# A change to a kernel

A Trainium2 kernel in raw Bass. Each change is traced through the code before it is run; then its result is given, and at the end why.

## The inputs

From the reference program:

~~~python
D_MODEL = 1024
BATCH = 1
SEQ = 512
DEPTH = 1
LRU_WIDTH = D_MODEL // 2
LRU_HEADS = 8
LRU_HEAD_DIM = LRU_WIDTH // LRU_HEADS
CONV_WIDTH = 4
LRU_C = 8.0
POOL_WIDTH = D_MODEL // 2
POOL_WINDOWS = (2, 4, 8, 16)
POOL_GROUPS = len(POOL_WINDOWS)
POOL_GROUP_DIM = POOL_WIDTH // POOL_GROUPS
MIX_WIDTH = LRU_WIDTH + POOL_WIDTH
IN_WIDTH = 2 * LRU_WIDTH + POOL_WIDTH
N_EXPERTS = 32
TOP_K = 4
D_EXPERT = D_MODEL
SWIGLU_LIMIT = 7.0
SWIGLU_ALPHA = 1.702
EXPERT_BLOCK = 256
NORM_EPS = 1e-6
kernel_name = "hybrid_rglru_pool_moe_adaln"
_drawn_inputs = setup_inputs
def setup_inputs(seed: int = 0) -> dict:
    key = jax.random.key(seed)
    ks = jax.random.split(key, 28)
    f32 = jnp.float32
    nrm = lambda k, shape, s: jax.random.normal(k, shape, f32) * s
    gain = lambda k: 1.0 + 0.05 * jax.random.normal(k, (DEPTH, D_MODEL), f32)
    u = jax.random.uniform(ks[13], (DEPTH, LRU_WIDTH), f32, minval=0.9, maxval=0.999)
    p = u ** (1.0 / LRU_C)
    lru_lambda = jnp.log(p) - jnp.log1p(-p)
    return {
        "x": nrm(ks[0], (BATCH, SEQ, D_MODEL), 1.0),
        "c": nrm(ks[1], (BATCH, D_MODEL), 1.0),
        "w_ada": nrm(ks[2], (DEPTH, D_MODEL, 6 * D_MODEL), D_MODEL ** -0.5),
        "b_ada": nrm(ks[3], (DEPTH, 6 * D_MODEL), 0.02),
        "norm_mix_pre": gain(ks[4]),
        "norm_mix_post": gain(ks[5]),
        "w_in": nrm(ks[6], (DEPTH, D_MODEL, IN_WIDTH), D_MODEL ** -0.5),
        "conv_w": nrm(ks[7], (DEPTH, CONV_WIDTH, LRU_WIDTH), CONV_WIDTH ** -0.5),
        "conv_b": nrm(ks[8], (DEPTH, LRU_WIDTH), 0.02),
        "gate_a_w": nrm(ks[9], (DEPTH, LRU_HEADS, LRU_HEAD_DIM, LRU_HEAD_DIM), LRU_HEAD_DIM ** -0.5),
        "gate_a_b": nrm(ks[10], (DEPTH, LRU_WIDTH), 0.02),
        "gate_x_w": nrm(ks[11], (DEPTH, LRU_HEADS, LRU_HEAD_DIM, LRU_HEAD_DIM), LRU_HEAD_DIM ** -0.5),
        "gate_x_b": nrm(ks[12], (DEPTH, LRU_WIDTH), 0.02),
        "lru_lambda": lru_lambda,
        "pool_w": nrm(ks[14], (DEPTH, POOL_GROUPS, POOL_GROUP_DIM, POOL_GROUP_DIM), POOL_GROUP_DIM ** -0.5),
        "pool_b": nrm(ks[15], (DEPTH, POOL_WIDTH), 0.02),
        "pool_scale": 1.0 + 0.05 * jax.random.normal(ks[16], (DEPTH, POOL_WIDTH), f32),
        "w_out": nrm(ks[17], (DEPTH, MIX_WIDTH, D_MODEL), MIX_WIDTH ** -0.5),
        "norm_ffn_pre": gain(ks[18]),
        "norm_ffn_post": gain(ks[19]),
        "router_w": nrm(ks[20], (DEPTH, D_MODEL, N_EXPERTS), D_MODEL ** -0.5),
        "router_b": nrm(ks[21], (DEPTH, N_EXPERTS), 0.01),
        "expert_w1": nrm(ks[22], (DEPTH, N_EXPERTS, D_MODEL, 2 * D_EXPERT), D_MODEL ** -0.5),
        "expert_b1": nrm(ks[23], (DEPTH, N_EXPERTS, 2 * D_EXPERT), 0.02),
        "expert_w2": nrm(ks[24], (DEPTH, N_EXPERTS, D_EXPERT, D_MODEL), D_EXPERT ** -0.5),
        "expert_b2": nrm(ks[25], (DEPTH, N_EXPERTS, D_MODEL), 0.02),
    }
def setup_inputs(seed=0):
    import zlib
    import numpy as np
    out = dict(_drawn_inputs(seed))
    spreads = {}
    factors = {'gate_a_b': 5.559,
     'gate_x_b': 4.89,
     'pool_b': 3.29,
     'router_b': 3.249,
     'expert_b1': 5.988,
     'expert_b2': 8.0}
    for name, (base, spread) in spreads.items():
        noise = np.random.default_rng([zlib.crc32(name.encode()), seed]).standard_normal(out[name].shape)
        drawn = base * np.exp(spread * noise) if base else spread * noise
        out[name] = __import__('jax').numpy.asarray(drawn.astype(out[name].dtype))
    for name, factor in factors.items():
        out[name] = (out[name] * factor).astype(out[name].dtype)
    return out
~~~

## The kernel

This version passes the check below. Parts that the changes do not touch are left out, as marked.

~~~python
import concourse.bass as bass
from concourse import mybir
from contextlib import ExitStack
def hybrid_layer(nc, x, c, w_ada, b_ada, norm_mix_pre, norm_mix_post, w_in, conv_w, conv_b, gate_a_w, gate_a_b,
                 gate_x_w, gate_x_b, lru_lambda, pool_w, pool_b, pool_scale, w_out, norm_ffn_pre, norm_ffn_post,
                 router_w, router_b, expert_w1, expert_b1, expert_w2, expert_b2, out):
    fp32, i32, u32 = mybir.dt.float32, mybir.dt.int32, mybir.dt.uint32
    ALU, ACT, AX = mybir.AluOpType, mybir.ActivationFunctionType, mybir.AxisListType
    P = 128
    T, D = x.shape[1], x.shape[2]
    TT = T // P
    KT = D // P
    E, F2 = expert_w1.shape[1], expert_w1.shape[3]
    F = F2 // 2
    TOPK = 4
    FT = w_in.shape[2] // P // 3
    CONV = conv_w.shape[1]
    LRU_C, EPS, LIMIT, ALPHA = 8.0, 1e-6, 7.0, 1.702
    J = 4
    H = 32
    QW = D // J
    QM = QW // P
    UW = F2 // J
    N2 = 2
    HW = D // N2
    YP = N2 * H
    STEPS_MAX = T * TOPK // (2 * H) + E
    NQ = 2 * STEPS_MAX + 4
    EMPTY = 1 << 20
    PADC, PADP = CONV - 1, 15
    h_rows = nc.dram_tensor("h_rows", (T * J, QW), fp32).ap()
    y_rows = nc.dram_tensor("y_rows", (T * TOPK * N2, HW), fp32).ap()
# ... lines 33 to 40 left out
    with ctx:
        def sb(name, shape, dt=fp32):
            return ctx.enter_context(nc.sbuf_tensor(name, shape, dt))
        def sem(name):
            return ctx.enter_context(nc.semaphore(name))
        def sems(name, n):
            return [sem(f"{name}{i}") for i in range(n)]
        W1 = sb("W1", [P, 2, KT, F2])
        W2 = sb("W2", [P, KT, D])
        OV = sb("OV", [P, 6656])
        x1 = sb("x1", [P, TT, D])
        gate_f_bc = sb("gate_f_bc", [P, D])
        ident = sb("ident", [P, P])
        ones = sb("ones", [P, P])
        gates = sb("gates", [P, TT, TOPK])
        src_cur = sb("src_cur", [P, 2], i32)
        dst_cur = [sb("dst_cur_a", [YP, 1], i32), sb("dst_cur_b", [YP, 1], i32)]
        stat = sb("stat", [P, 8, TT])
# ... lines 59 to 61 left out
            def take(*shape):
                n = 1
                for size in shape:
                    n *= size
                v = area[:, at[0]:at[0] + n]
                at[0] += n
                assert at[0] <= area.shape[1], (at[0], area.shape)
                if len(shape) > 1:
                    names = "abcd"[:len(shape)]
                    v = v.rearrange(f"p ({' '.join(names)}) -> p {' '.join(names)}", **dict(zip(names, shape)))
                return v
            return take
        def flat(v):
            return v.rearrange("p a b -> p (a b)")
        HALF = KT // 2
        A_lo, A_hi = flat(W1[:, 0, 0:HALF, :]), flat(W1[:, 0, HALF:KT, :])
        B_lo, B_hi = flat(W1[:, 1, 0:HALF, :]), flat(W1[:, 1, HALF:KT, :])
        ADA_RING, AK = 3, 2
# ... lines 80 to 110 left out
        B_HI = B_hi.shape[1]
# ... lines 112 to 114 left out
        TK = TT * TOPK
        take = carver(B_hi)
        slot_val = take(TK, NQ)
        hot_t = take(TK, P)
# ... lines 119 to 127 left out
        iota_t = take(P)
# ... lines 129 to 139 left out
        tk_f = take(4, TK)
        tk_i = take(3, TK).bitcast(i32)
# ... lines 142 to 158 left out
        counts = OV[0:1, 6656 - 4 * E:6656].rearrange("p (a e) -> p a e", a=4).bitcast(i32)
        y_all = carver(flat(W1[:, 0, :, :]))(TT, TOPK, D)
        fin = carver(B_lo)(TT, D)
        fin_junk = carver(B_hi)(D)
        bank = [ctx.enter_context(nc.psum_tensor(f"bank{i}", [P, 512], fp32)) for i in range(8)]
        R = 4
# ... lines 165 to 178 left out
        vec_in = sem("vec_in")
# ... lines 180 to 213 left out
        bc_ok = sem("bc_ok")
        x1_ok = sem("x1_ok")
        x1_sq = sem("x1_sq")
        hn_ok = sem("hn_ok")
        h_stored = sems("h_stored", 2)
        route_const = sem("route_const")
        sel_ok = sem("sel_ok")
        rank_ok = sem("rank_ok")
        top_ok = sem("top_ok")
        top_exp = sem("top_exp")
        counts_ok = sem("counts_ok")
        slots_ok = sem("slots_ok")
        table_ok = sem("table_ok")
        idx_ok = sem("idx_ok")
        ms_ok = sem("ms_ok")
        rms_ok = sem("rms_ok")
        m2_ok = sem("m2_ok")
        root_ok = sem("root_ok")
        apart_n = sem("apart_n")
        dve_chain = sem("dve_chain")
        act_chain = sem("act_chain")
        pool_chain = sem("pool_chain")
        w1_in = [sems(f"w1_in{s}_", KT) for s in range(2)]
        w2_in = sems("w2_in", 2)
        bias_in = sems("bias_in", 2)
# ... lines 239 to 259 left out
        y_in = sems("y_in", TT)
        y_first = sem("y_first")
        f_sum = sem("f_sum")
        f_sq = sem("f_sq")
        out_ok = sem("out_ok")
        out_stored = sem("out_stored")
        f_chain = sem("f_chain")
        COL = {name: CONV * FT + n * FT for n, name in enumerate(
# ... lines 268 to 270 left out
        GELU = 2.0 * (2.0 / 3.141592653589793) ** 0.5
        def u_parts(hf):
            return u_sb[:, hf, :].rearrange("p (n two) -> p n two", two=2)
        def col(name, f):
            return cols[:, COL[name] + f:COL[name] + f + 1]
        def flat3(v):
            return v.rearrange("p a b c -> p (a b c)")
        block = ctx.enter_context(nc.Block())
        def apart(engine):
            engine.sem_inc(apart_n, 1)
        def linker(engine, chain):
            n = [0]
            def link(instruction):
                n[0] += 1
                instruction.then_inc(chain, 1)
                engine.wait_ge(chain, n[0])
            return link
        def load_w1(sp, e, slot, k):
            sp.dma_start(W1[:, slot, k, :], w1_v[bass.ds(e, 1), :, k, :].rearrange("e p n -> p (e n)"))\
                .then_inc(w1_in[slot][k], 16)
        W2_halves = W2[:, :, :].rearrange("p (a k) n -> p a k n", a=2)
        def load_w2(engine, e, c, experts=w2_v):
            for a in range(2):
                k = a * HALF + 2 * c
                src = experts[bass.ds(e, 1), :, k:k + 2, :].rearrange("e p k n -> p (e k) n")
                engine.dma_start(W2_halves[:, a, 2 * c:2 * c + 2, :], src).then_inc(w2_in[c], 16)
        def load_bias(sp, e, slot):
            for j in range(J):
                sp.dma_start(b1_bc[H * j:H * j + H, slot, :], expert_b1[0, bass.ds(e, 1), UW * j:UW * j + UW]
                             .to_broadcast([H, UW])).then_inc(bias_in[slot], 16)
            for n in range(N2):
                sp.dma_start(b2_bc[H * n:H * n + H, slot, :], expert_b2[0, bass.ds(e, 1), HW * n:HW * n + HW]
                             .to_broadcast([H, HW])).then_inc(bias_in[slot], 16)
        BIAS_INC = (J + N2) * 16
        @block.sync
        def _(sp):
            for i in range(TT):
                sp.dma_start(x1[:, i, :], x[0, i * P:(i + 1) * P, :]).then_inc(x_in[i], 16)
            def load_ada(n):
                v, kk = n // (KT // AK), n % (KT // AK)
                if n >= ADA_RING:
                    sp.wait_ge(ada_used, n - ADA_RING + 1)
                sp.dma_start(ada_ring[:, n % ADA_RING, :, :],
                             w_ada_v[:, kk * AK:(kk + 1) * AK, v * D:(v + 1) * D]).then_inc(ada_in[n % ADA_RING], 16)
            def load_win(part, slot):
                sp.dma_start(win_ring[:, slot, :, :], w_in_v[:, :, part * FT * P:(part + 1) * FT * P])\
                    .then_inc(win_in[slot], 16)
            PIECES = KT // AK
            for n in range(2 * PIECES):
                load_ada(n)
            load_win(0, 0)
            load_win(2, 1)
            for n in range(2 * PIECES, 3 * PIECES):
                load_ada(n)
            sp.wait_ge(prod, number["xa", FT - 1] + 1)
            load_win(1, 0)
            sp.dma_start(W2[:, :, :], w_out_v).then_inc(wout_in, 16)
            for n in range(3 * PIECES, 6 * PIECES):
                load_ada(n)
            sp.wait_ge(evac, number["pool", FT - 1] + 1)
            sp.wait_ge(ada_used, 6 * PIECES)
# ... lines 332 to 397 left out
            for i in range(TT):
                sp.dma_start(y_all[:, i, :, :].rearrange("p k d -> p (k d)"), y_load[i * P:(i + 1) * P, :])\
                    .then_inc(y_in[i], 16)
            for i in range(TT):
                sp.wait_ge(out_ok, i + 1)
                sp.dma_start(out[0, i * P:(i + 1) * P, :], fin[:, i, :]).then_inc(out_stored, 16)
            sp.wait_ge(out_stored, 16 * TT)
        @block.gpsimd
        def _(pool):
            link = linker(pool, pool_chain)
            link(nc.gpsimd.memset(ident[:, :], 0.0))
            nc.gpsimd.affine_select(out=ident[:, :], in_=ident[:, :], compare_op=ALU.not_equal, fill=1.0, base=0,
                                    pattern=[[-1, P]], channel_multiplier=1).then_inc(ident_ok, 1)
            nc.gpsimd.memset(ones[:, :], 1.0).then_inc(ident_ok, 1)
            for j in range(J):
                part = slice(H * j, H * j + H)
                src = b_ada[0:1, :].rearrange("a (v q c) -> a q v c", v=6, q=J)[:, j, :, :]
                pool.dma_start(ada_rows[part, :, :], src.to_broadcast([H, 6, QW])).then_inc(rows_in, 16)
                for g, gain in enumerate((norm_mix_pre, norm_mix_post, norm_ffn_pre, norm_ffn_post)):
                    pool.dma_start(gain_rows[part, g, :], gain[0:1, QW * j:QW * j + QW].to_broadcast([H, QW]))\
# ... lines 418 to 425 left out
            pool.dma_start(router_sb, router_w[0].rearrange("(k p) e -> p k e", p=P)).then_inc(router_in, 16)
            pool.dma_start(router_bias[:, :], router_b[0:1, :].to_broadcast([P, E])).then_inc(router_in, 16)
            nc.gpsimd.memset(xb_pad[:, :, 0:PADP], 0.0).then_inc(pads_ok, 1)
            nc.gpsimd.iota(inv_count, [[1, PADP + 1]], base=1, channel_multiplier=0,
                           allow_small_or_imprecise_dtypes=True).then_inc(window_ok, 1)
            pool.wait_ge(pool_const, 1)
            L = T + PADP
            for g in range(FT):
# ... lines 434 to 443 left out
                link(nc.gpsimd.tensor_tensor(p_out[:, 0:w - 1], cur[:, PADP:PADP + w - 1], inv_count[:, 0:w - 1], ALU.mult))
                nc.gpsimd.tensor_tensor(p_out, p_out, xb, ALU.subtract).then_inc(pool_ok, 1)
                pool.wait_ge(pool_ok, g + 1)
            pool.wait_ge(bc_ps, 4)
            IMP = dict(allow_small_or_imprecise_dtypes=True)
            nc.gpsimd.iota(iota_q, [[1, NQ]], base=0, channel_multiplier=0, **IMP).then_inc(route_const, 1)
            nc.gpsimd.iota(iota_t, [[0, J], [1, H]], base=0, channel_multiplier=0, **IMP).then_inc(route_const, 1)
            nc.gpsimd.iota(iota_e, [[1, E]], base=0, channel_multiplier=0, **IMP).then_inc(route_const, 1)
            nc.gpsimd.iota(tok_no, [[P * TOPK, TT], [1, TOPK]], base=1, channel_multiplier=TOPK, **IMP)\
                .then_inc(route_const, 1)
            link(nc.gpsimd.memset(upper, 1.0))
            nc.gpsimd.affine_select(out=upper, in_=upper, compare_op=ALU.is_gt, fill=0.0, base=0,
                                    pattern=[[1, P]], channel_multiplier=-1).then_inc(route_const, 1)
            for i in range(TT):
                pool.wait_ge(hn_ok, i + 1)
                pool.dma_start(h_store[i * P:(i + 1) * P, :], hn[:, i % 2, :]).then_inc(h_stored[i % 2], 16)
            for s in range(2):
                pool.wait_ge(h_stored[s], 16 * TT // 2)
            pool.wait_ge(idx_ok, 1)
            link(nc.gpsimd.memset(xg[0], 0.0))
            link(nc.gpsimd.memset(xg[1], 0.0))
            def gather(step):
                nc.gpsimd.tensor_copy(src_cur[:, :].rearrange("p (a b) -> p a b", a=1), idx[:, 0, bass.ds(step, 1), :])\
                    .then_inc(src_ok, 1)
                pool.wait_ge(src_ok, step + 1)
                apart(pool)
                for hf in range(2):
                    pool.indirect_dma_start(xg[hf], None, h_rows, bass.IndirectOffsetOnAxis(ap=src_cur[:, hf:hf + 1], axis=0),
                                            bounds_check=T * J - 1, oob_is_err=False).then_inc(xg_in, 16)
            def scatter(hf, n, step):
                pool.wait_ge(y_ok[hf], n + 1)
                nc.gpsimd.tensor_copy(dst_cur[hf][:, :].rearrange("p (a b) -> p a b", a=1),
                                      idx[0:YP, 1, bass.ds(step, 1), hf:hf + 1]).then_inc(dst_ok[hf], 1)
                pool.wait_ge(dst_ok[hf], n + 1)
                apart(pool)
                pool.indirect_dma_start(y_rows, bass.IndirectOffsetOnAxis(ap=dst_cur[hf][:, 0:1], axis=0), y_sb[hf], None,
                                        bounds_check=T * TOPK * N2 - 1, oob_is_err=False).then_inc(y_stored[hf], 16)
            NOTHING = NQ // 2 - 1
            for hf in range(2):
                nc.gpsimd.memset(y_sb[hf], 0.0).then_inc(y_ok[hf], 1)
            scatter(1, 0, NOTHING)
            gather(0)
# ... lines 486 to 491 left out
            def scatter_before():
                s = pool.snap(step, min_val=0, max_val=STEPS_MAX)
                at = pool.snap(before, min_val=0, max_val=NOTHING)
                scatter(0, s, at)
                with pool.If(pool.snap(before_halves, min_val=0, max_val=T // H) > 1):
                    n = pool.snap(full, min_val=0, max_val=STEPS_MAX)
                    at = pool.snap(before, min_val=0, max_val=NOTHING)
                    scatter(1, n + 1, at)
                    pool.reg_add(full, full, 1)
# ... lines 501 to 522 left out
        def _(act):
# ... lines 524 to 530 left out
            for at, v in vecs:
                act.dma_start(vec_rows[at:at + v.shape[0], :], v).then_inc(vec_in, 16)
            for i in range(TT):
                act.wait_ge(x_in[i], 16)
                nc.scalar.activation(hT[:, 2 * i:2 * i + 2, :].rearrange("p a b -> p (a b)"), x1[:, i, :], ACT.Square,
                                     accum_out=stat[:, 0, i:i + 1]).then_inc(x_sq, 1)
            roots = [0]
            def root(v):
                roots[0] += 1
                act.wait_ge(ms_ok, roots[0])
                nc.scalar.activation(v, v, ACT.Sqrt).then_inc(rms_ok, 1)
# ... lines 542 to 545 left out
            act.wait_ge(lam_abs_ok, 1)
            nc.scalar.activation(lru_c[:, 1, :], lru_c[:, 0, :], ACT.Exp, scale=-1.0).then_inc(lam_exp_ok, 1)
            def take_out(what):
                n = number[what]
                act.wait_ge(prod, n + 1)
                return bank[n % R]
            act.wait_ge(mod_col_ok, 1)
            act.wait_ge(x_sq, TT)
            for k in range(KT):
                ps = take_out(("xT", k))
                nc.scalar.activation(hT[:, k, :], ps[:, :], ACT.Identity, bias=mod_col[:, 0, k // QM, k % QM:k % QM + 1],
                                     scale=mod_col[:, 1, k // QM, k % QM:k % QM + 1]).then_inc(evac, 1)
            for f in range(FT):
                ps = take_out(("xa", f))
                if f >= 2:
                    act.wait_ge(conv_ok, f - 1)
                nc.scalar.activation(xa_pad[:, f % 2, PADC:], ps[:, :], ACT.Copy).then_inc(evac, 1)
            act.wait_ge(pads_ok, 1)
            for f in range(FT):
                ps = take_out(("xb", f))
                if f >= 2:
                    act.wait_ge(pool_ok, f - 1)
                nc.scalar.activation(xb_pad[:, f % 2, PADP:], ps[:, :], ACT.Copy).then_inc(evac, 1)
            act.wait_ge(lru_c_ok, 1)
            for f in range(FT):
# ... lines 571 to 578 left out
                act.wait_ge(evac, number["i", f] + 1)
                nc.scalar.activation(decay[:, f % 2, :], rgate, ACT.Exp, scale=lru_c[:, 5, f:f + 1]).then_inc(lru_in, 1)
                nc.scalar.activation(decay2[:, f % 2, :], rgate, ACT.Exp, scale=lru_c[:, 6, f:f + 1]).then_inc(lru_in, 1)
                nc.scalar.activation(tanh_m[:, f % 2, :], rgate, ACT.Tanh, scale=lru_c[:, 7, f:f + 1]).then_inc(lru_in, 1)
                act.wait_ge(m2_ok, f + 1)
                nc.scalar.activation(tanh_m[:, f % 2, :], tanh_m[:, f % 2, :], ACT.Sqrt).then_inc(root_ok, 1)
                ps = take_out(("ga", f))
                if f >= 2:
                    act.wait_ge(gel_ok, f - 1)
                nc.scalar.activation(ga[:, f % 2, :], ps[:, :], ACT.Copy).then_inc(evac, 1)
                if f >= 1:
                    act.wait_ge(gel_in, f)
                    nc.scalar.activation(gel, gel, ACT.Sigmoid, scale=GELU).then_inc(gel_sig, 1)
            act.wait_ge(gel_in, FT)
            nc.scalar.activation(gel, gel, ACT.Sigmoid, scale=GELU).then_inc(gel_sig, 1)
            for f in range(FT):
                ps = take_out(("pool", f))
                nc.scalar.activation(catT[:, FT + f, :], ps[:, :], ACT.Identity, bias=pool_pb[:, f:f + 1],
                                     scale=col("pool_scale", f)).then_inc(evac, 1)
            bc_to = [bc[:, 0, :], bc[:, 1, :], bc[:, 2, :], gate_f_bc[:, :]]
            act.wait_ge(gel_ok, FT)
# ... lines 600 to 605 left out
            def x1_square(i):
                act.wait_ge(x1_ok, i + 1)
                nc.scalar.activation(junk, x1[:, i, :], ACT.Square, accum_out=stat[:, 5, i:i + 1]).then_inc(x1_sq, 1)
                act.wait_ge(x1_sq, i + 1)
                root(stat[:, 6, i:i + 1])
            for what in order[number["mix", 0, 0]:]:
                ps = take_out(what)
                i = what[1]
                if what[0] == "mix":
# ... lines 615 to 617 left out
                    link(nc.scalar.activation(junk[:, 0:512], ps[:, :], ACT.Square, accum_out=stat[:, 2 + n, i:i + 1]))
                    nc.scalar.activation(mixb[:, i % 2, n * 512:(n + 1) * 512], ps[:, :], ACT.Copy).then_inc(evac, 1)
                    if n == 1:
                        root(stat[:, 4, i:i + 1])
                        if i == 0:
                            x1_square(i)
                elif what[0] == "hT":
                    n = what[2]
                    nc.scalar.activation(h2T[:, i % 2, n * HALF:(n + 1) * HALF, :].rearrange("p a b -> p (a b)"), ps[:, :],
                                         ACT.Copy).then_inc(evac, 1)
                    if n == 1 and i + 1 < TT:
                        x1_square(i + 1)
                else:
                    nc.scalar.activation(logits[:, i, :], ps[:, 0:E], ACT.Copy).then_inc(evac, 1)
            act.wait_ge(top_ok, 1)
            nc.scalar.activation(top_e, top_d, ACT.Exp).then_inc(top_exp, 1)
            act.preload_act_table(ACT.Sigmoid)
            def take_xT(s):
                act.wait_ge(xT_ps, s + 1)
                nc.scalar.activation(flat3(xT), bank[2][:, :], ACT.Copy).then_inc(xT_ok, 1)
            def sigmoid(hf, n):
                act.wait_ge(glu_ok[hf], n + 1)
                nc.scalar.activation(act_g[:, hf, :], u_parts(hf)[:, :, 0], ACT.Sigmoid, scale=ALPHA).then_inc(sig_ok[hf], 1)
            def take_gT(hf, n):
                act.wait_ge(gT_ps[hf], n + 1)
                nc.scalar.activation(flat(gT[:, hf, :, :]), gT_bank[hf][:, 0:QW], ACT.Copy).then_inc(gT_ok[hf], 1)
            take_xT(0)
            act.wait_ge(counts_ok, 4)
            step, full = act.alloc_register("act_step"), act.alloc_register("act_full")
            act.reg_mov(step, 0)
            act.reg_mov(full, 0)
            def expert(e):
                n_steps = act.value_load(counts[0:1, 0, bass.ds(e, 1)], min_val=0, max_val=T // (2 * H))
                n_halves = act.value_load(counts[0:1, 1, bass.ds(e, 1)], min_val=0, max_val=T // H)
                with act.If(n_steps > 0):
                    with act.Fori(0, n_steps) as k:
                        s = act.snap(step, min_val=0, max_val=STEPS_MAX)
                        n = act.snap(full, min_val=0, max_val=STEPS_MAX)
                        sigmoid(0, s)
                        take_gT(0, s)
                        with act.If(2 * k + 1 < n_halves):
                            sigmoid(1, n)
                        take_xT(s + 1)
                        with act.If(2 * k + 1 < n_halves):
                            take_gT(1, n)
                            act.reg_add(full, full, 1)
                        act.reg_add(step, step, 1)
                act.nop()
            landed = act.alloc_register("act_landed")
            act.reg_mov(landed, 32)
            with act.Fori(0, E - 1) as e:
                expert(e)
                load = act.value_load(counts[0:1, 3, bass.ds(e + 1, 1)], min_val=0, max_val=16)
                with act.If(load > 0):
                    s = act.snap(step, min_val=0, max_val=STEPS_MAX)
                    value = act.snap(landed, min_val=32, max_val=32 * E)
                    for piece in range(2):
                        act.wait_ge(w2_used, 2 * s + (piece + 1))
                        apart(act)
                        act.wait_ge(w2_in[piece], value)
                        apart(act)
                        load_w2(act, e, piece, w2_v[1:E])
                    act.reg_add(landed, landed, 32)
                act.nop()
            expert(E - 1)
            for i in range(TT):
                act.wait_ge(y_in[i], 16)
                nc.scalar.activation(fin[:, i, :], y_all[:, i, 0, :], ACT.Copy, scale=gates[:, i, 0:1]).then_inc(y_first, 1)
            for i in range(TT):
                act.wait_ge(f_sum, i + 1)
                nc.scalar.activation(fin_junk, fin[:, i, :], ACT.Square, accum_out=stat[:, 0, i:i + 1]).then_inc(f_sq, 1)
                act.wait_ge(f_sq, i + 1)
                root(stat[:, 1, i:i + 1])
        @block.vector
        def _(dve):
            link = linker(dve, dve_chain)
            TS, STT, TTo = nc.vector.tensor_scalar, nc.vector.scalar_tensor_tensor, nc.vector.tensor_tensor
            link(nc.vector.memset(xa_pad[:, :, 0:PADC], 0.0))
            rms_n = [0]
            def rstd(dst, src, link=link):
                rms_n[0] += 1
                TS(dst, src, 1.0 / D, EPS, ALU.mult, ALU.add).then_inc(ms_ok, 1)
                dve.wait_ge(rms_ok, rms_n[0])
                link(nc.vector.reciprocal(dst, dst))
            for i in range(TT):
                dve.wait_ge(x_sq, i + 1)
                rstd(stat[:, 1, i:i + 1], stat[:, 0, i:i + 1])
                TS(xn[:, i, :], x1[:, i, :], stat[:, 1, i:i + 1], None, ALU.mult).then_inc(xn_ok, 1)
            dve.wait_ge(vecT_ok, 1)
            nc.vector.tensor_copy(cols, bank[7][:, 0:48]).then_inc(cols_ok, 1)
            dve.wait_ge(cols_ok, 1)
            lam = cols[:, COL["lru_lambda"]:COL["lru_lambda"] + FT]
            STT(lru_c[:, 0, :], lam, -1.0, lam, ALU.mult, ALU.max).then_inc(lam_abs_ok, 1)
            dve.wait_ge(c_sig_ok, 1)
            link(TTo(c_sig, c_sig, c_col, ALU.mult))
            nc.vector.tensor_copy(c_rep, c_sig.unsqueeze(2).to_broadcast([P, KT, H])).then_inc(c_ok, 1)
            dve.wait_ge(lam_exp_ok, 1)
            z, q, q2, p = lru_c[:, 1, :], lru_c[:, 2, :], lru_c[:, 3, :], lru_c[:, 4, :]
# ... lines 716 to 730 left out
            dve.wait_ge(window_ok, 1)
            nc.vector.reciprocal(inv_count, inv_count).then_inc(pool_const, 1)
            def mod_vector(v):
                row = ada_rows[:, v, :]
# ... lines 735 to 743 left out
                if v in (1, 4):
                    STT(row, row, 1.0, g, ALU.add, ALU.mult).then_inc(mod_row, 1)
                else:
                    TTo(row, row, g, ALU.mult).then_inc(mod_row, 1)
# ... lines 748 to 758 left out
            for f in range(FT):
                dve.wait_ge(evac, number["xa", f] + 1)
                y = conv_x[:, f, :]
                for k in range(CONV):
# ... lines 763 to 768 left out
                    else:
                        STT(y, src, w, y, ALU.mult, ALU.add).then_inc(conv_ok, 1)
            dve.wait_ge(conv_ok, FT)
            def gelu_end(f):
                dve.wait_ge(gel_sig, f + 1)
                link(TTo(gel, gel, ga[:, f % 2, :], ALU.mult))
                TTo(catT[:, f, :], catT[:, f, :], gel, ALU.mult).then_inc(gel_ok, 1)
            for f in range(FT):
                mod_vector(2 + f)
                dve.wait_ge(lru_in, 3 * f + 3)
                th, b = tanh_m[:, f % 2, :], igate[:, f % 2, :]
                STT(th, decay2[:, f % 2, :], 1.0, th, ALU.add, ALU.mult).then_inc(m2_ok, 1)
                link(TTo(b, b, conv_x[:, f, :], ALU.mult))
                dve.wait_ge(root_ok, f + 1)
# ... lines 783 to 796 left out
            for i in range(TT):
# ... lines 798 to 803 left out
                link(STT(m, m, stat[:, 4, i:i + 1], bc[:, 0, :], ALU.mult, ALU.mult))
                TTo(x1[:, i, :], x1[:, i, :], m, ALU.add).then_inc(x1_ok, 1)
                dve.wait_ge(x1_ok, i + 1)
                dve.wait_ge(x1_sq, i + 1)
# ... lines 808 to 817 left out
            dve.wait_ge(hn_ok, TT)
            def over(v, axis, *shape):
                return v.unsqueeze(axis).to_broadcast(list(shape))
            for j in range(J):
# ... lines 822 to 832 left out
            TTo(sel, sel, hot_e[:, :, 3, :], ALU.add).then_inc(sel_ok, 1)
            TTo(top_d, top[:, :, 0:TOPK], top[:, :, 0:1].to_broadcast([P, TT, TOPK]), ALU.subtract).then_inc(top_ok, 1)
            dve.wait_ge(top_exp, 1)
            link(nc.vector.reduce_sum(top_d[:, :, 0], top_e, axis=AX.X))
# ... lines 837 to 843 left out
            link(TS(exp_i[:, 0, :], exp_i[:, 1, :], 1, None, ALU.arith_shift_right))
            nc.vector.tensor_copy(counts[0:1, 0, :], exp_i[0:1, 2, :]).then_inc(counts_ok, 1)
            nc.vector.tensor_copy(counts[0:1, 1, :], exp_i[0:1, 1, :]).then_inc(counts_ok, 1)
            nc.vector.tensor_copy(counts[0:1, 2, :], exp_i[0:1, 0, :]).then_inc(counts_ok, 1)
            link(TS(exp_f[:, 0, :], exp_i[:, 2, :], 1.0, 16.0, ALU.min, ALU.mult))
            link(nc.vector.memset(exp_f[:, 0, 0:1], 16.0))
            link(nc.vector.tensor_copy(counts[0:1, 3, :], exp_f[0:1, 0, :]))
            dve.sem_inc(counts_ok, 1)
            link(nc.vector.tensor_copy(exp_f[:, 0, :], exp_i[:, 2, :]))
            link(nc.vector.tensor_tensor_scan(exp_f[:, 1, :], ones[:, 0:E], exp_f[:, 0, :], 0.0, ALU.mult, ALU.add))
            link(TTo(exp_f[:, 2, :], exp_f[:, 1, :], exp_f[:, 0, :], ALU.subtract))
            link(TS(exp_f[:, 3, :], exp_f[:, 2, :], float(2 * H), None, ALU.mult))
            link(TTo(slot_e, bank[4][:, 0:TT * E].rearrange("p (i e) -> p i e", i=TT), over(exp_f[:, 3, :], 1, P, TT, E),
                     ALU.add))
            link(TTo(route_tmp.rearrange("p (i k) e -> p i k e", i=TT), hot_e, over(slot_e, 2, P, TT, TOPK, E), ALU.mult))
            link(nc.vector.reduce_sum(tk_f[:, 1, :], route_tmp, axis=AX.X))
            link(nc.vector.tensor_copy(tk_i[:, 0, :], tk_f[:, 1, :]))
            link(TS(tk_i[:, 1, :], tk_i[:, 0, :], 5, None, ALU.arith_shift_right))
            link(TS(tk_i[:, 2, :], tk_i[:, 0, :], H - 1, None, ALU.bitwise_and))
            link(nc.vector.tensor_copy(tk_f[:, 2:4, :], tk_i[:, 1:3, :]))
            link(TTo(hot_t, over(iota_t, 1, P, TK, P), over(tk_f[:, 3, :], 2, P, TK, P), ALU.is_equal))
            link(TTo(slot_val, over(iota_q, 1, P, TK, NQ), over(tk_f[:, 2, :], 2, P, TK, NQ), ALU.is_equal))
            TTo(slot_val, slot_val, over(tok_no, 2, P, TK, NQ), ALU.mult).then_inc(slots_ok, 1)
            dve.wait_ge(table_ok, 1)
            tab = bank[6][:, 0:NQ]
            link(TS(idx_n, tab, -1.0, None, ALU.add))
            link(TS(idx_e, tab, 0.0, float(EMPTY), ALU.is_equal, ALU.mult))
            link(TS(idx_n, idx_n, -TOPK, None, ALU.bitwise_and))
            link(TS(idx_f[:, 1, :], tab, float(N2), j_off[:, 1:2], ALU.mult, ALU.add))
            link(TS(idx_f[:, 0, :], idx_n, j_off[:, 0:1], None, ALU.add))
            TTo(idx.rearrange("p v s h -> p v (s h)"), idx_f, over(idx_e, 1, P, 2, NQ), ALU.add).then_inc(idx_ok, 1)
            dve.wait_ge(idx_ok, 1)
            def activate(hf, n, slot, bias_arrived):
# ... lines 877 to 883 left out
                dve.wait_ge(lin_ok[hf], n + 1)
                STT(lin, lin, 1.0, gate, ALU.add, ALU.mult).then_inc(mul_ok[hf], 1)
                dve.wait_ge(mul_ok[hf], n + 1)
                dve.wait_ge(sig_ok[hf], n + 1)
                TTo(act_g[:, hf, :], lin, act_g[:, hf, :], ALU.mult).then_inc(act_ok[hf], 1)
            def finish(hf, n, slot):
                dve.wait_ge(y_ps[hf], n + 1)
                TTo(y_part[:, hf, :], bank[4 + hf][YP:2 * YP, :], b2_bc[:, slot, :], ALU.add).then_inc(y_part_ok[hf], 1)
                dve.wait_ge(y_part_ok[hf], n + 1)
                dve.wait_ge(y_stored[hf], 16 * n + 16)
                TTo(y_sb[hf], bank[4 + hf][0:YP, :], y_part[:, hf, :], ALU.add).then_inc(y_ok[hf], 1)
# ... lines 895 to 901 left out
            with dve.Fori(0, E // 2) as pair:
                for slot in range(2):
# ... lines 904 to 907 left out
                    dve.reg_add(landed[slot], landed[slot], load)
                    bias_arrived = (J + N2) * dve.snap(landed[slot], min_val=16, max_val=16 * E)
                    with dve.If(n_steps > 0):
                        with dve.Fori(0, n_steps) as k:
                            s = dve.snap(step, min_val=0, max_val=STEPS_MAX)
                            n = dve.snap(full, min_val=0, max_val=STEPS_MAX)
                            activate(0, s, slot, bias_arrived)
                            with dve.If(2 * k + 1 < n_halves):
                                activate(1, n, slot, bias_arrived)
                            finish(0, s, slot)
                            with dve.If(2 * k + 1 < n_halves):
                                finish(1, n, slot)
                                dve.reg_add(full, full, 1)
                            dve.reg_add(step, step, 1)
                dve.nop()
            link2 = linker(dve, f_chain)
            for i in range(TT):
                dve.wait_ge(y_first, i + 1)
                dve.wait_ge(y_in[i], 16)
                f = fin[:, i, :]
                for k in range(1, TOPK):
                    ins = STT(f, y_all[:, i, k, :], gates[:, i, k:k + 1], f, ALU.mult, ALU.add)
                    if k < TOPK - 1:
                        link2(ins)
                    else:
                        ins.then_inc(f_sum, 1)
            for i in range(TT):
                dve.wait_ge(f_sq, i + 1)
                rstd(stat[:, 1, i:i + 1], stat[:, 0, i:i + 1], link2)
                f = fin[:, i, :]
                link2(STT(f, f, stat[:, 1, i:i + 1], gate_f_bc[:, :], ALU.mult, ALU.mult))
                TTo(f, f, x1[:, i, :], ALU.add).then_inc(out_ok, 1)
        @block.tensor
        def _(pe):
            mm, tr = nc.tensor.matmul, nc.tensor.transpose
            pe.wait_ge(ident_ok, 2)
            pe.wait_ge(vec_in, 8 * 16)
            tr(bank[7][:, 0:48], vec_rows[0:48, :], ident[0:48, 0:48]).then_inc(vecT_ok, 1)
            def ready(what):
                n = number[what]
                if n >= R:
                    pe.wait_ge(evac, n - R + 1)
                return bank[n % R]
            def mod(v):
# ... lines 952 to 985 left out
            def u_part(name, slot, count):
                pe.wait_ge(win_in[slot], 16 * count)
                for f in range(FT):
                    ps = ready((name, f))
                    for k in range(KT):
                        last = mm(ps[:, :], win_ring[:, slot, k, f * P:(f + 1) * P], hT[:, k, :], start=(k == 0),
                                  stop=(k == KT - 1))
                    last.then_inc(prod, 1)
                    yield f
# ... lines 995 to 1043 left out
                last.then_inc(prod, 1)
            pe.wait_ge(route_const, 5)
            pe.wait_ge(sel_ok, 1)
            pe.wait_ge(bc_ok, 8)
            for i in range(TT):
                for b in range(i + 1):
                    mm(bank[4][:, i * E:(i + 1) * E], upper if b == i else ones[:, :], sel[:, b, :], start=(b == 0),
                       stop=(b == i))
            for i in range(TT):
                last = mm(bank[5][:, 0:E], ones[:, :], sel[:, i, :], start=(i == 0), stop=(i == TT - 1))
            last.then_inc(rank_ok, 1)
            pe.wait_ge(slots_ok, 1)
            for n in range(TK):
                last = mm(bank[6][:, 0:NQ], hot_t[:, n, :], slot_val[:, n, :], start=(n == 0), stop=(n == TK - 1))
            last.then_inc(table_ok, 1)
            def transpose_x(s, first=False):
                pe.wait_ge(xg_in, 32 * s + 32)
                if not first:
                    pe.wait_ge(xT_ok, s)
                for hf in range(2):
                    for m in range(QM):
                        at = (hf * QM + m) * P
                        last = tr(bank[2][:, at:at + P], xg[hf][:, m * P:(m + 1) * P], ident[:, :])
                last.then_inc(xT_ps, 1)
            def up(halves, slot, arrived):
                lag = LAG if len(halves) == 2 else 0
                for at in range(KT + lag):
                    for hf in halves:
                        k = at - lag * hf
                        if not 0 <= k < KT:
                            continue
                        if hf == 0:
                            pe.wait_ge(w1_in[slot][k], arrived)
                        for j in range(J):
                            last = mm(bank[hf][H * j:H * j + H, :], xT[:, hf, k % QM, H * (k // QM):H * (k // QM) + H],
                                      W1[:, slot, k, UW * j:UW * j + UW], start=(k == 0), stop=(k == KT - 1))
                        if k == KT - 1:
                            last.then_inc(u_ps[hf], 1)
                        elif hf == halves[-1]:
                            last.then_inc(w1_used, 1)
                pe.drain().then_inc(w1_used, 1)
            def transpose_g(hf, n):
                pe.wait_ge(act_ok[hf], n + 1)
                for m in range(QM):
                    last = tr(gT_bank[hf][:, m * P:(m + 1) * P], act_g[:, hf, m * P:(m + 1) * P], ident[:, :])
                last.then_inc(gT_ps[hf], 1)
            def down(hf, n, arrived, *tiles, left=False):
                for kk in tiles:
                    if kk == 0:
                        pe.wait_ge(gT_ok[hf], n + 1)
                    if kk % 2 == 0:
                        pe.wait_ge(w2_in[kk // 2], arrived)
                    for a in range(2):
                        k = a * HALF + kk
                        for piece in range(N2):
                            j = N2 * a + piece
                            last = mm(bank[4 + hf][H * j:H * j + H, :], gT[:, hf, k % QM, H * (k // QM):H * (k // QM) + H],
                                      W2[:, k, HW * piece:HW * piece + HW], start=(kk == 0), stop=(kk == HALF - 1))
                    if kk == HALF - 1:
                        last.then_inc(y_ps[hf], 1)
                    elif left and kk == 1:
                        last.then_inc(w2_used, 1)
            LAG = 3
            pe.sem_inc(w1_used, KT)
            pe.sem_inc(w2_used, 2)
            transpose_x(0, first=True)
            pe.wait_ge(counts_ok, 4)
            step, full = pe.alloc_register("pe_step"), pe.alloc_register("pe_full")
            pe.reg_mov(step, 0)
            pe.reg_mov(full, 0)
            landed = [pe.alloc_register(f"pe_landed{v}") for v in range(3)]
            for v in range(3):
                pe.reg_mov(landed[v], 16 if v == 1 else 0)
            first_halves = pe.value_load(counts[0:1, 1, 0:1], min_val=0, max_val=T // H)
            with pe.If(first_halves < 1):
                pe.reg_add(landed[0], landed[0], 16)
                pe.reg_add(landed[2], landed[2], 32)
            with pe.Fori(0, E // 2) as pair:
                for slot in range(2):
                    e = 2 * pair + slot
                    n_halves = pe.value_load(counts[0:1, 1, bass.ds(e, 1)], min_val=0, max_val=T // H)
                    with pe.If(n_halves > 0):
                        pe.reg_add(landed[slot], landed[slot], 16)
                        pe.reg_add(landed[2], landed[2], 32)
                        w1_arrived = pe.snap(landed[slot], min_val=16, max_val=16 * E)
                        w2_arrived = pe.snap(landed[2], min_val=32, max_val=32 * E)
                        n_full = n_halves >> 1
                        with pe.If(n_full > 0):
                            with pe.Fori(0, n_full):
                                s = pe.snap(step, min_val=0, max_val=STEPS_MAX)
                                n = pe.snap(full, min_val=0, max_val=STEPS_MAX)
                                pe.wait_ge(xT_ok, s + 1)
                                up((0, 1), slot, w1_arrived)
# ... lines 1137 to 1139 left out
                                transpose_g(1, n)
                                down(0, s, w2_arrived, 2)
                                down(1, n, w2_arrived, 0, 1, left=True)
                                down(0, s, w2_arrived, 3)
                                down(1, n, w2_arrived, 2, 3)
                                pe.drain().then_inc(w2_used, 1)
                                pe.reg_add(full, full, 1)
                                pe.reg_add(step, step, 1)
                        with pe.If((n_halves & 1) > 0):
                            s = pe.snap(step, min_val=0, max_val=STEPS_MAX)
                            pe.wait_ge(xT_ok, s + 1)
                            up((0,), slot, w1_arrived)
                            transpose_g(0, s)
                            transpose_x(s + 1)
                            down(0, s, w2_arrived, 0, 1, 2, 3, left=True)
                            pe.drain().then_inc(w2_used, 1)
                            pe.reg_add(step, step, 1)
                pe.nop()
    return nc
_INS = ["x", "c", "w_ada", "b_ada", "norm_mix_pre", "norm_mix_post", "w_in", "conv_w", "conv_b", "gate_a_w", "gate_a_b",
        "gate_x_w", "gate_x_b", "lru_lambda", "pool_w", "pool_b", "pool_scale", "w_out", "norm_ffn_pre",
        "norm_ffn_post", "router_w", "router_b", "expert_w1", "expert_b1", "expert_w2", "expert_b2"]
def kernel(**inputs):
    import numpy as _np
    import concourse.bacc as _bacc
    from concourse import mybir as _mybir
    from concourse.bass_utils import run_bass_kernel_spmd as _run
    nc = _bacc.Bacc("TRN2", target_bir_lowering=False, num_devices=1)
    arrays, args = {}, []
    for name in _INS:
        a = _np.ascontiguousarray(inputs[name])
        arrays[f"in_{name}"] = a
        args.append(nc.dram_tensor(f"in_{name}", a.shape, _mybir.dt.from_np(a.dtype), kind="ExternalInput").ap())
    out = nc.dram_tensor("out_0", arrays["in_x"].shape, _mybir.dt.float32, kind="ExternalOutput").ap()
# ... lines 1174 to 1177 left out
~~~

## The check

Each version is built for the chip and then run in the instruction-level simulator with its race detector on. The run must end, and the outputs must be finite and agree with the reference within bounds. A version can fail by a data race, a semaphore race, a deadlock, NaN or inf, wrong values, a read of memory that it has not written, or a refusal by the build. The simulator fills memory that was never written with NaN and refuses most reads of bytes that still belong to an earlier tile.

## Change 1, to the kernel above

~~~diff
--- before.py
+++ after.py
@@ -223,6 +223,8 @@
         top_exp = sem("top_exp")
         counts_ok = sem("counts_ok")
         slots_ok = sem("slots_ok")
+        place_ok = sem("place_ok")
+        hot_ok = sem("hot_ok")
         table_ok = sem("table_ok")
         idx_ok = sem("idx_ok")
         ms_ok = sem("ms_ok")
@@ -316,6 +318,7 @@
                 sp.dma_start(win_ring[:, slot, :, :], w_in_v[:, :, part * FT * P:(part + 1) * FT * P])\
                     .then_inc(win_in[slot], 16)
             PIECES = KT // AK
+            sp.wait_ge(vec_in, 8 * 16)
             for n in range(2 * PIECES):
                 load_ada(n)
             load_win(0, 0)
@@ -459,6 +462,9 @@
                 pool.dma_start(h_store[i * P:(i + 1) * P, :], hn[:, i % 2, :]).then_inc(h_stored[i % 2], 16)
             for s in range(2):
                 pool.wait_ge(h_stored[s], 16 * TT // 2)
+            pool.wait_ge(place_ok, 1)
+            nc.gpsimd.tensor_tensor(hot_t, iota_t.unsqueeze(1).to_broadcast([P, TK, P]),
+                                    tk_f[:, 3, :].unsqueeze(2).to_broadcast([P, TK, P]), ALU.is_equal).then_inc(hot_ok, 1)
             pool.wait_ge(idx_ok, 1)
             link(nc.gpsimd.memset(xg[0], 0.0))
             link(nc.gpsimd.memset(xg[1], 0.0))
@@ -654,11 +660,13 @@
                         s = act.snap(step, min_val=0, max_val=STEPS_MAX)
                         n = act.snap(full, min_val=0, max_val=STEPS_MAX)
                         sigmoid(0, s)
-                        take_gT(0, s)
+                        with act.If(2 * k + 1 >= n_halves):
+                            take_xT(s + 1)
+                            take_gT(0, s)
                         with act.If(2 * k + 1 < n_halves):
+                            take_gT(0, s)
                             sigmoid(1, n)
-                        take_xT(s + 1)
-                        with act.If(2 * k + 1 < n_halves):
+                            take_xT(s + 1)
                             take_gT(1, n)
                             act.reg_add(full, full, 1)
                         act.reg_add(step, step, 1)
@@ -680,10 +688,14 @@
                     act.reg_add(landed, landed, 32)
                 act.nop()
             expert(E - 1)
-            for i in range(TT):
-                act.wait_ge(y_in[i], 16)
-                nc.scalar.activation(fin[:, i, :], y_all[:, i, 0, :], ACT.Copy, scale=gates[:, i, 0:1]).then_inc(y_first, 1)
-            for i in range(TT):
+            for i in range(TT + 1):
+                if i < TT:
+                    act.wait_ge(y_in[i], 16)
+                    nc.scalar.activation(fin[:, i, :], y_all[:, i, 0, :], ACT.Copy, scale=gates[:, i, 0:1])\
+                        .then_inc(y_first, 1)
+                if i == 0:
+                    continue
+                i -= 1
                 act.wait_ge(f_sum, i + 1)
                 nc.scalar.activation(fin_junk, fin[:, i, :], ACT.Square, accum_out=stat[:, 0, i:i + 1]).then_inc(f_sq, 1)
                 act.wait_ge(f_sq, i + 1)
@@ -860,8 +872,8 @@
             link(nc.vector.tensor_copy(tk_i[:, 0, :], tk_f[:, 1, :]))
             link(TS(tk_i[:, 1, :], tk_i[:, 0, :], 5, None, ALU.arith_shift_right))
             link(TS(tk_i[:, 2, :], tk_i[:, 0, :], H - 1, None, ALU.bitwise_and))
-            link(nc.vector.tensor_copy(tk_f[:, 2:4, :], tk_i[:, 1:3, :]))
-            link(TTo(hot_t, over(iota_t, 1, P, TK, P), over(tk_f[:, 3, :], 2, P, TK, P), ALU.is_equal))
+            nc.vector.tensor_copy(tk_f[:, 2:4, :], tk_i[:, 1:3, :]).then_inc(place_ok, 1)
+            dve.wait_ge(place_ok, 1)
             link(TTo(slot_val, over(iota_q, 1, P, TK, NQ), over(tk_f[:, 2, :], 2, P, TK, NQ), ALU.is_equal))
             TTo(slot_val, slot_val, over(tok_no, 2, P, TK, NQ), ALU.mult).then_inc(slots_ok, 1)
             dve.wait_ge(table_ok, 1)
@@ -921,7 +933,15 @@
                             dve.reg_add(step, step, 1)
                 dve.nop()
             link2 = linker(dve, f_chain)
-            for i in range(TT):
+            for i in range(TT + 1):
+                if i >= 1:
+                    dve.wait_ge(f_sq, i)
+                    rstd(stat[:, 1, i - 1:i], stat[:, 0, i - 1:i], link2)
+                    f = fin[:, i - 1, :]
+                    link2(STT(f, f, stat[:, 1, i - 1:i], gate_f_bc[:, :], ALU.mult, ALU.mult))
+                    TTo(f, f, x1[:, i - 1, :], ALU.add).then_inc(out_ok, 1)
+                if i == TT:
+                    break
                 dve.wait_ge(y_first, i + 1)
                 dve.wait_ge(y_in[i], 16)
                 f = fin[:, i, :]
@@ -931,12 +951,6 @@
                         link2(ins)
                     else:
                         ins.then_inc(f_sum, 1)
-            for i in range(TT):
-                dve.wait_ge(f_sq, i + 1)
-                rstd(stat[:, 1, i:i + 1], stat[:, 0, i:i + 1], link2)
-                f = fin[:, i, :]
-                link2(STT(f, f, stat[:, 1, i:i + 1], gate_f_bc[:, :], ALU.mult, ALU.mult))
-                TTo(f, f, x1[:, i, :], ALU.add).then_inc(out_ok, 1)
         @block.tensor
         def _(pe):
             mm, tr = nc.tensor.matmul, nc.tensor.transpose
@@ -1053,6 +1067,7 @@
                 last = mm(bank[5][:, 0:E], ones[:, :], sel[:, i, :], start=(i == 0), stop=(i == TT - 1))
             last.then_inc(rank_ok, 1)
             pe.wait_ge(slots_ok, 1)
+            pe.wait_ge(hot_ok, 1)
             for n in range(TK):
                 last = mm(bank[6][:, 0:NQ], hot_t[:, n, :], slot_val[:, n, :], start=(n == 0), stop=(n == TK - 1))
             last.then_inc(table_ok, 1)
@@ -1114,14 +1129,19 @@
             landed = [pe.alloc_register(f"pe_landed{v}") for v in range(3)]
             for v in range(3):
                 pe.reg_mov(landed[v], 16 if v == 1 else 0)
-            first_halves = pe.value_load(counts[0:1, 1, 0:1], min_val=0, max_val=T // H)
+            halves = pe.alloc_register("pe_halves")
+            counts_row = counts[:, 1:3, :].rearrange("p a e -> p (a e)")
+            def load_halves(e):
+                pe.reg_mov(halves, pe.value_load(counts_row[0:1, bass.ds(e, 1)], min_val=0, max_val=T // H))
+            load_halves(0)
+            first_halves = pe.snap(halves, min_val=0, max_val=T // H)
             with pe.If(first_halves < 1):
                 pe.reg_add(landed[0], landed[0], 16)
                 pe.reg_add(landed[2], landed[2], 32)
             with pe.Fori(0, E // 2) as pair:
                 for slot in range(2):
                     e = 2 * pair + slot
-                    n_halves = pe.value_load(counts[0:1, 1, bass.ds(e, 1)], min_val=0, max_val=T // H)
+                    n_halves = pe.snap(halves, min_val=0, max_val=T // H)
                     with pe.If(n_halves > 0):
                         pe.reg_add(landed[slot], landed[slot], 16)
                         pe.reg_add(landed[2], landed[2], 32)
@@ -1149,11 +1169,14 @@
                             s = pe.snap(step, min_val=0, max_val=STEPS_MAX)
                             pe.wait_ge(xT_ok, s + 1)
                             up((0,), slot, w1_arrived)
+                            transpose_x(s + 1)
+                            load_halves(e + 1)
                             transpose_g(0, s)
-                            transpose_x(s + 1)
                             down(0, s, w2_arrived, 0, 1, 2, 3, left=True)
                             pe.drain().then_inc(w2_used, 1)
                             pe.reg_add(step, step, 1)
+                    with pe.If((n_halves & 1) < 1):
+                        load_halves(e + 1)
                 pe.nop()
     return nc
 _INS = ["x", "c", "w_ada", "b_ada", "norm_mix_pre", "norm_mix_post", "w_in", "conv_w", "conv_b", "gate_a_w", "gate_a_b",
~~~

### Trace

1. Hunks in order.
 - Adds semaphores `place_ok` and `hot_ok`.
 - SP: `sp.wait_ge(vec_in, 8 * 16)` before the first `load_ada`.
 - Pool: computes `hot_t` from `iota_t` and `tk_f[:, 3, :]` after `place_ok`, increments `hot_ok`.
 - Act expert body: the odd path takes xT (bank 2) before gT; the double path is written out separately.
 - Act tail: `fin` copy for tile i interleaved with square and root for tile i-1.
 - DVE routing: the `hot_t` instruction leaves; the copy into `tk_f[:, 2:4, :]` increments `place_ok`.
 - DVE tail: sums for tile i after the finish of tile i-1.
 - PE: waits for `hot_ok`; `halves` register, `counts_row`, `load_halves`; in the odd branch `transpose_x(s + 1)` precedes `transpose_g(0, s)`.

2. Can SP hang on `vec_in`? PE already waits for 128. The rows number 48: 16 for conv_w, six vectors of 4, and 8 for c, which makes 8 DMAs at 16 each. Act issues them ahead of its first `act.wait_ge(x_in[i], 16)`, and SP issues the x loads before its new wait. Lines 524 to 530 are left out, yet the x loads are on their way in any case. The value 128 is the full total, so no partial completion can meet it.

3. Who writes the inputs of the Pool `hot_t` instruction? `tk_f[:, 3, :]` comes from the DVE copy that increments `place_ok`; Pool waits for 1. `iota_t` comes from Pool's own iota, which increments `route_const` with no direct Pool wait. Is that write known complete? PE waits `route_const` 5, and the five increments are iota_q, iota_t, iota_e, tok_no and upper. PE then produces `rank_ok`, and the DVE data in `tk_f` derives from `bank[4]`, the result under `rank_ok`. The DVE wait itself lies in left-out lines, but `bank[4]` cannot be read in order without it. So `place_ok` carries that completion. Each Q7 core also reads only its own partitions.

4. Earlier users of the `hot_t` bytes: the old DVE write came at the same point, so whatever ordered them before DVE now reaches Pool through `place_ok`, and DVE's own earlier work through the chained instructions. Shapes are [128, 16, 128] for output and both inputs, all fp32 SBUF, with step-0 broadcasts. Nothing is in PSUM, which Pool could not touch. The Trainium skill describes tensor_tensor on GpSimd but does not say that `is_equal` is refused there.

5. Readers of `hot_t`: PE waits `slots_ok` and then `hot_ok` before `mm(bank[6]...)`. Could a later W1 slot-1 load overwrite `hot_t` while Pool writes it? Those loads are in left-out SP lines. A load gated by `table_ok` or later is safe, since `table_ok` follows `hot_ok`; a gate at `slots_ok` for a high chunk would not be. The bytes of `hot_t` and `slot_val` themselves, 4160 of 8192 columns, need `table_ok`. The remainder is not decidable from print.

6. DVE chain after the removal: two `link` calls vanish, and the count is made per call, so values stay dense. `dve.wait_ge(place_ok, 1)` orders `tk_f[:, 2, :]` before `slot_val`. The removed instruction's wait protected only `hot_t`, which now has `hot_ok`. Does Pool block anything that DVE needs? Just before `place_ok` Pool waits `hn_ok` and `h_stored`; what DVE needs of Pool before it raises `place_ok`, such as `route_const`, Pool issues ahead of that wait. The `idx_ok` wait comes after `hot_ok`, so no cycle appears.

7. Odd branch, n_halves = 1, s = 0. PE: up, `transpose_x(1)` waits `xg_in` 64 and `xT_ok` 1, increments `xT_ps` to 2; then `transpose_g(0, 0)` waits `act_ok[0]` 1. Act: sigmoid, `take_xT(1)` waits `xT_ps` 2, then `take_gT(0, 0)`. The orders match. Does `transpose_x(1)` need anything from after it? The gather for step 1 reads `src_cur` and refills xg. The old code already put it ahead of `down(0, s)`, so it could not require this step's y. Pool's scatters are of the step before. The waits in lines 486 to 491 and 501 to 522 are unseen; a dependence on `gT_ps` would be needed for a hang and none is printed.

8. Does the early `take_xT(s + 1)` overwrite xT while `up` reads it? `xT_ps` is raised by a transpose issued after all of up, and TensorE matmuls complete in program order, as the Trainium skill's TensorE page states. Bank 2 was emptied under `xT_ok` s+1. gT is written after `gT_ps`, whose transposes follow the previous `down`.

9. Double branch on Act: sigmoid 0, gT 0, sigmoid 1, xT, gT 1: the sequence equals the old one. With n_halves = 3: k = 0 gives 1 < 3, double; k = 1 gives 3 >= 3, odd. With 4: k = 1 gives 3 < 4, double. Exactly one `If` runs per trip, neither changes k or n_halves, and `step` is advanced outside both.

10. `counts_row` flattens rows 1 and 2 of a contiguous 4 x 32 area to 64 entries. Index e+1 runs 1 to 32. Index 32 is `counts[0, 2, 0]`, written before `counts_ok` 4; it is a halved count, at most 8, within the bound 16, and never used by a further trip. Each expert loads exactly once: odd inside, even or zero in `(n_halves & 1) < 1`. Is `n_halves` still old there after `load_halves`? It comes from `snap`, which makes a value separate from the register being rewritten, so an odd expert does not load again. A second load would be harmless anyway, giving the same e+1.

11. Tail by hand. Act copies fin 0, fin 1, then waits `f_sum` 1. DVE sums tile 0, giving `f_sum` 1, then waits `f_sq` 1. Act squares, and root waits `ms_ok`; DVE's `rstd` gives it and waits `rms_ok`. DVE finishes tile 0 with `out_ok` 1 and sums tile 1. Middle: Act copies fin 2, waits `f_sum` 2. Last: i = 4, Act handles tile 3 with `f_sum` 4, and DVE waits `f_sq` 4, finishes and breaks. Root and rstd counters advance alike.

12. Tail memory: `fin_junk` in B_hi is first written after `y_in[0]` and `y_in[1]`, later than the expert matmuls whose y rows were scattered. Its successive writes are separated by the `f_sq` wait. Stat columns differ by tile. Tile i-1's in-place STT follows `f_sq`, hence Act's read.

13. Weighing: no printed line yields a fault. The riskiest new access is Pool's read of `iota_t` and `tk_f` with its write of `hot_t`; `dve...then_inc(place_ok, 1)` and `pe.wait_ge(hot_ok, 1)` close it on both sides. Residual doubt is the unseen SP gate for slot 1 and the Pool loop, plus acceptance of the compare on Pool. A pass is expected.

Verdict before the run: it passes the check (chance of passing: 82 in 100).

### Result

The version was refused by the build.

~~~text
AssertionError: tensor_tensor on nc.gpsimd: is_equal with in0 dt.float32, in1 dt.float32 and out dt.float32 has no Pool-engine datapath: with a floating-point out the Pool engine runs only pow, or add, subtract and mult on floating-point inputs (neuron-cc: NCC_IBIR766 "the Pool engine only supports pow/add/subtract/mult for float TensorTensor", or NCC_IXCG966 / NCC_IXCG083 when in0 is a 32- or 64-bit integer); use nc.vector.tensor_tensor
  line 1197, in kernel: hybrid_layer(nc, *args, out)
  line 408, in hybrid_layer: @block.gpsimd
  line 466, in _: nc.gpsimd.tensor_tensor(hot_t, iota_t.unsqueeze(1).to_broadcast([P, TK, P]),
~~~

## Trying a fix

The build stops at line 466, the added `nc.gpsimd.tensor_tensor(hot_t, ..., ALU.is_equal)`. Per the message, a float32 output on Pool permits only pow, or add, subtract and mult on floating-point inputs. `hot_t`, `iota_t` and `tk_f` are all float32, so the compare has no datapath. The change set this off by moving the compare from DVE. The other printed Pool `tensor_tensor` calls use mult and subtract, so they need no repair.

The repair must give the compare a legal engine and keep its two orderings: after the copy that raises `place_ok`, and before the matmuls behind `hot_ok`. DVE ran this compare before, and the message names `nc.vector.tensor_tensor`. It should also issue the compare before `slot_val`, so that `slots_ok` again covers its reads of `iota_t` and `tk_f`.

~~~diff
--- before.py
+++ after.py
@@ -463,7 +463,4 @@
             for s in range(2):
                 pool.wait_ge(h_stored[s], 16 * TT // 2)
-            pool.wait_ge(place_ok, 1)
-            nc.gpsimd.tensor_tensor(hot_t, iota_t.unsqueeze(1).to_broadcast([P, TK, P]),
-                                    tk_f[:, 3, :].unsqueeze(2).to_broadcast([P, TK, P]), ALU.is_equal).then_inc(hot_ok, 1)
             pool.wait_ge(idx_ok, 1)
             link(nc.gpsimd.memset(xg[0], 0.0))
@@ -875,4 +872,6 @@
             nc.vector.tensor_copy(tk_f[:, 2:4, :], tk_i[:, 1:3, :]).then_inc(place_ok, 1)
             dve.wait_ge(place_ok, 1)
+            TTo(hot_t, over(iota_t, 1, P, TK, P), over(tk_f[:, 3, :], 2, P, TK, P), ALU.is_equal).then_inc(hot_ok, 1)
+            dve.wait_ge(hot_ok, 1)
             link(TTo(slot_val, over(iota_q, 1, P, TK, NQ), over(tk_f[:, 2, :], 2, P, TK, NQ), ALU.is_equal))
             TTo(slot_val, slot_val, over(tok_no, 2, P, TK, NQ), ALU.mult).then_inc(slots_ok, 1)
~~~

The compare returns to an engine that accepted it in the passing kernel. `place_ok` and `hot_ok` each still rise once, and PE waits for `hot_ok`. Any left-out load gated at `slots_ok` sees the order it had before. The main risk is a fault that the refusal hid: the `halves` register with its `snap`, the flattened `counts_row`, the reordered odd branch or the interleaved tail. Their printed counts agree, so a pass is more likely. Chance of passing: 80 in 100.

The patched version passed the check.

The run confirms that the refused compare was the fault, and the patch cures it; the patched version was not run on a chip. It gives up one part of the change: `hot_t` is again computed on DVE, so Pool can no longer compute it while DVE computes `slot_val`. `pe.wait_ge(hot_ok, 1)` is now redundant, because DVE waits for `hot_ok` before it raises `slots_ok`. The other hunks passed together, and none was tested alone.

## Why change 1 failed

The rule that decides the case is the builder's own, given in its message: Pool's `tensor_tensor` takes only a short list of ALU operations when the output is floating-point, and a comparison is not among them. The assertion is raised while the `block.gpsimd` body is traced, so no wait or schedule plays a part. Before the change, `TTo` placed this comparison on the Vector engine.

On a chip. The build refuses this version, so no program exists and nothing reaches a chip.

The trace in hindsight. Step 4 went wrong. It noted that all operands are fp32 in SBUF, and then took the lack of a known refusal as permission for `is_equal` on Pool. Step 13 did name "acceptance of the compare on Pool" as residual doubt, but ranked it behind a pass. Its opening, "no printed line yields a fault", is false.

The printed code gave a warning. The printed `nc.gpsimd.tensor_tensor` calls in the pooling loop use `ALU.mult` and `ALU.subtract`, while the first kernel's printed `is_equal` comparisons go through the Vector engine: `hot_t` and `slot_val` through `TTo`, `idx_e` through `TS`. Pool's `compare_op=ALU.not_equal` stands in `affine_select`, another instruction, and supports no inference about `tensor_tensor`.

Three recounts hold: 2048 + 2112 = 4160 columns of `B_hi` in step 5, the 48 vector rows in step 2, and index 32 of `counts_row` being `counts[0, 2, 0]` in step 10. The patched version keeps the code that steps 7 to 12 trace, and its simulator run met no fault there.

To carry over. When a `tensor_tensor` moves from the Vector engine to Pool, check the ALU operation together with the input and output dtypes. With a floating-point output the build accepts only pow, add, subtract and mult, and the last three also depend on the input dtypes. Any other operation, such as the comparison `is_equal`, is refused.
